# A change to a kernel

A Trainium2 kernel in Tile for eight cores. Each change is traced through the code before it is run; then its result is given, and at the end why.

## The inputs

From the reference program:

~~~python
D_MODEL = 1024
BATCH = 1
SEQ = 1024
DEPTH = 1
HEAD_DIM = 64
MIX_WIDTH = D_MODEL
A_HEADS = (MIX_WIDTH // 2) // HEAD_DIM
A_KV_HEADS = 2
A_GROUP = A_HEADS // A_KV_HEADS
B_HEADS = (MIX_WIDTH // 2) // HEAD_DIM
WINDOW = 128
BLOCK = 128
D_FF = 4 * D_MODEL
EPS = 1e-6
A_Q_W = A_HEADS * HEAD_DIM
A_KV_W = A_KV_HEADS * HEAD_DIM
B_W = B_HEADS * HEAD_DIM
IN_SPLITS = tuple(np.cumsum([A_Q_W, A_KV_W, A_KV_W, B_W, B_W, B_W]).tolist())
IN_WIDTH = A_Q_W + 2 * A_KV_W + 3 * B_W + B_HEADS
kernel_name = "hybrid_swa_sinks_fox_sqrelu"
_drawn_inputs = setup_float32
def setup_float32(seed: int = 0) -> dict:
    key = jax.random.key(0)
    ks = jax.random.split(key, 14)
    f32 = jnp.float32
    x = jax.random.normal(ks[0], (BATCH, SEQ, D_MODEL), f32)
    attn_norm_g = 1.0 + 0.02 * jax.random.normal(ks[1], (D_MODEL,), f32)
    w_in = jax.random.normal(ks[2], (D_MODEL, IN_WIDTH), f32) * D_MODEL ** -0.5
    b_forget = 2.0 + 0.5 * jax.random.normal(ks[3], (B_HEADS,), f32)
    q_norm_a = 1.0 + 0.02 * jax.random.normal(ks[4], (HEAD_DIM,), f32)
    k_norm_a = 1.0 + 0.02 * jax.random.normal(ks[5], (HEAD_DIM,), f32)
    sink_logits = 0.5 * jax.random.normal(ks[6], (A_HEADS,), f32)
    q_norm_b = 1.0 + 0.02 * jax.random.normal(ks[7], (HEAD_DIM,), f32)
    k_norm_b = 1.0 + 0.02 * jax.random.normal(ks[8], (HEAD_DIM,), f32)
    w_out = jax.random.normal(ks[9], (MIX_WIDTH, D_MODEL), f32) * MIX_WIDTH ** -0.5
    mlp_norm_g = 1.0 + 0.02 * jax.random.normal(ks[10], (D_MODEL,), f32)
    w_up = jax.random.normal(ks[11], (D_MODEL, D_FF), f32) * D_MODEL ** -0.5
    w_down = jax.random.normal(ks[12], (D_FF, D_MODEL), f32) * D_FF ** -0.5
    return {"x": x, "attn_norm_g": attn_norm_g, "w_in": w_in, "b_forget": b_forget,
            "q_norm_a": q_norm_a, "k_norm_a": k_norm_a, "sink_logits": sink_logits,
            "q_norm_b": q_norm_b, "k_norm_b": k_norm_b, "w_out": w_out,
            "mlp_norm_g": mlp_norm_g, "w_up": w_up, "w_down": w_down}
def setup_float32(seed=0):
    import zlib
    import numpy as np
    out = dict(_drawn_inputs(seed))
    spreads = {}
    factors = {'attn_norm_g': 4.898,
     'q_norm_a': 8.0,
     'k_norm_a': 8.0,
     'q_norm_b': 8.0,
     'k_norm_b': 8.0,
     'mlp_norm_g': 8.97,
     'sink_logits': 8.0}
    for name, (base, spread) in spreads.items():
        noise = np.random.default_rng([zlib.crc32(name.encode()), seed]).standard_normal(out[name].shape)
        drawn = base * np.exp(spread * noise) if base else spread * noise
        out[name] = __import__('jax').numpy.asarray(drawn.astype(out[name].dtype))
    for name, factor in factors.items():
        out[name] = (out[name] * factor).astype(out[name].dtype)
    return out
def setup_inputs():
    return {k: jnp.asarray(v).astype(jnp.bfloat16) for k, v in setup_float32(0).items()}
~~~

## The kernel

This version passes the check below. Lines that stand in the diff are not repeated here, as marked.

~~~python
import ml_dtypes
import numpy as np
import concourse.bass as bass
import concourse.tile as tile
from concourse import mybir
from concourse.kernels.custom_comms.operand import DstId, get_peer_info, remote_transfer
from concourse.libnrt import PhysicalAddress, logical_to_physical_core_id
F32 = mybir.dt.float32
BF = mybir.dt.bfloat16
FP = mybir.dt.float16
ALU = mybir.AluOpType
ACT = mybir.ActivationFunctionType
AX = mybir.AxisListType
P = 128
NB = 8
GROUPS = [list(range(8))]
NEG = -1.0e30
EPS = 1e-6
MANUAL = {mybir.EngineType.PE, mybir.EngineType.Activation, mybir.EngineType.DVE}
def input_shard_spec():
    return {}
def core_on_chip(arm, r):
    lg = arm.logical - arm.logical % 8 + r
    return PhysicalAddress.from_phys(logical_to_physical_core_id(lg, arm.node_id_4), node_id=arm.node_id_4)
def split_mask(mask):
    bits = [1 << b for b in range(16) if mask >> b & 1]
    n = len(bits) // 8
    return [sum(bits[g * n : (g + 1) * n]) for g in range(8)]
def tables():
    q = np.arange(P)[:, None]
    k = np.arange(P)[None, :]
    ident = np.eye(P, dtype=np.float32)
    causal = np.where(k <= q, 0.0, NEG).astype(np.float32)
    tri = (q <= k).astype(np.float32)
    ones = np.ones((P, P), np.float32)
    cst = np.concatenate([ident, causal, causal.T, tri, ones], 1)
    ab = np.zeros((8, P, 4 * P), np.float32)
    for h in range(8):
        s = 2.0 ** -(h + 1)
        diag = np.where(k <= q, -s * (q - k), NEG)
        prev = np.where(k > q, -s * (q + P - k), NEG)
        ab[h] = np.concatenate([prev, diag, prev.T, diag.T], 1)
    return cst.astype(ml_dtypes.bfloat16), ab.astype(ml_dtypes.bfloat16)
def kernel(tc, ins, outs):
# ... lines 45 to 50 stand in the diff
    x = ins["x"][0]
    w_in = ins["w_in"].rearrange("(c p) e -> p c e", p=P)
    w_out = ins["w_out"]
    w_up = ins["w_up"].rearrange("(c p) e -> p c e", p=P)
    w_down = ins["w_down"].rearrange("(c p) e -> p c e", p=P)
    out = outs[0][0]
    nc.scalar.preload_act_table_set("natural_log_exp_and_others")
    from contextlib import ExitStack
    with ExitStack() as st:
        cp = st.enter_context(tc.sbuf_pool(name="const", bufs=1))
        wp = st.enter_context(tc.sbuf_pool(name="wts", bufs=1))
        sp = st.enter_context(tc.sbuf_pool(name="work", bufs=2))
        ps = st.enter_context(tc.psum_pool(name="ps", bufs=1))
        xlo = wp.tile([P, 4, 1024], BF, name="xlo", tag="xlo")
        xhi = wp.tile([P, 4, 1024], BF, name="xhi", tag="wd1_2")
        xb = [(xlo if i < 4 else xhi)[:, i % 4, :] for i in range(NB)]
        cst = cp.tile([P, 5 * P], BF, name="cst")
# ... lines 68 to 77 stand in the diff
            for g in range(3):
# ... lines 79 to 97 stand in the diff
        sb = cp.tile([P, 2], BF, name="sb")
        for o, n in enumerate(("sink_logits", "b_forget")):
# ... lines 100 to 105 stand in the diff
        xown = cp.tile([P, 1024], BF, name="xown")
        nc.sync.dma_start(
            out=xown[:],
            in_=x.rearrange("(i r a) d -> r i a d", i=8, r=8)[bass.ds(pid_s, 1)].rearrange("o i a d -> (o i) a d"),
        )
        wo = wp.tile([P, 8, 1024], BF, name="wo")
        for j in range(4):
            for z in range(2):
                nc.sync.dma_start(
                    out=wo[64 * z : 64 * z + 64, 2 * j : 2 * j + 2, :],
                    in_=w_out[z * 512 + j * 128 : z * 512 + (j + 1) * 128, :].rearrange("(r p) e -> p r e", p=64),
                )
        wu = [wp.tile([P, 8, 512], BF, name=f"wu{j}", tag=f"wu{j}") for j in range(8)]
        for j in range(8):
            for c in range(0, 8, 2):
                nc.sync.dma_start(
                    out=wu[j][:, c : c + 2, :], in_=w_up[:, c : c + 2, j * 512 : (j + 1) * 512]
                )
        wd = [[wp.tile([P, 8, 512], BF, name=f"wd{h}_{j}", tag=f"wd{h}_{j}") for j in range(4)] for h in range(2)]
        for h in range(2):
            for j in range(4):
                for c in range(0, 8, 2):
                    nc.sync.dma_start(
                        out=wd[h][j][:, c : c + 2, :],
                        in_=w_down[:, j * 8 + c : j * 8 + c + 2, h * 512 : (h + 1) * 512],
                    )
        man = tc.manual_schedule(engines=MANUAL)
        st.enter_context(man)
        epsb = cp.tile([P, 1], F32, name="epsb")
# ... lines 135 to 145 stand in the diff
        idf = cp.tile([P, P], FP, name="idf")
        nc.vector.tensor_copy(idf[:], idb)
        g1f = cp.tile([P, 8], F32, name="g1f")
        nc.vector.tensor_copy(g1f[:], g1[:])
        win = cp.tile([P, 8, 385], FP, name="win", tag="win")
        def scale_win(cs):
            for c in cs:
                if c % 2 == 0:
                    nc.vector.tensor_scalar(
                        out=win[:, c, :], in0=wraw[:, c, 0:385], scalar1=g1f[:, c : c + 1], scalar2=None, op0=ALU.mult
                    )
                else:
                    nc.scalar.activation(
                        out=win[:, c, :], in_=wraw[:, c, 0:385], func=ACT.Copy, scale=g1f[:, c : c + 1]
                    )
        cmask = cst[:, P : 3 * P]
        tro = cp.tile([P, 2 * P], FP, name="tro")
        nc.gpsimd.tensor_copy(tro[:], cst[:, 3 * P : 5 * P])
        tri = tro[:, 0:P]
        ones = tro[:, P : 2 * P]
        sbf = cp.tile([P, 2], F32, name="sbf")
        nc.gpsimd.tensor_copy(sbf[:], sb[:])
        g2f = cp.tile([P, 8], F32, name="g2f")
        nc.gpsimd.tensor_copy(g2f[:], g2[:])
        tsrc = [cp.tile([P, 4, P], FP, name=f"tsrc{i}") for i in range(3)]
        maug = [cp.tile([P, 2, P], FP, name=f"maug{i}") for i in range(2)]
        es = [cp.tile([P, 2], F32, name=f"es{i}") for i in range(2)]
# ... lines 173 to 178 stand in the diff
        spsum = cp.tile([P, 1], F32, name="spsum")
        nc.gpsimd.memset(spsum[:], 0.0)
        recv = [cp.tile([64, 8, P], BF, name=f"recv{h}") for h in range(2)]
        S = {}
        R = {}
        def Tmm(i):
            S[i] = dict(tp=ps.tile([P, 8, P], BF, name="tp", tag="tp"))
            for c in range(8):
# ... lines 187 to 206 stand in the diff
        def J2(i):
            xT, sqx, pj = S[i]["xT"], S[i]["sqx"], S[i]["pj"]
            for c in range(6, 8):
                nc.tensor.matmul(pj[:, 0:385], xT[c], win[:, c, :], start=False, stop=(c == 7))
            for c in range(8):
# ... lines 212 to 259 stand in the diff
            nc.vector.scalar_tensor_tensor(
                out=spl[:], in0=b["z"][:], scalar=0.0, in1=b["a"][:], op0=ALU.min, op1=ALU.subtract
            )
            b["hl"] = hl = sp.tile([P, 4], FP, name="hl", bufs=3)
            nc.vector.tensor_copy(hl[:, 0:1], spl[:])
            nc.vector.tensor_tensor(out=hl[:, 1:2], in0=spl[:], in1=hl[:, 0:1], op=ALU.subtract)
            if i > 0:
                nc.gpsimd.tensor_copy(hl[:, 2:3], spsum[:])
                nc.gpsimd.tensor_tensor(out=hl[:, 3:4], in0=spsum[:], in1=hl[:, 2:3], op=ALU.subtract)
            nc.gpsimd.tensor_tensor(out=spsum[:], in0=spsum[:], in1=spl[:], op=ALU.add)
        def C(i):
            hl = S[i]["hl"]
            c1 = R["acc"][:, 130:131]
            nc.tensor.matmul(c1, tri, hl[:, 0:1], start=True, stop=False)
            nc.tensor.matmul(c1, tri, hl[:, 1:2], start=False, stop=(i == 0))
# ... lines 275 to 280 stand in the diff
            )
            nc.vector.scalar_tensor_tensor(
# ... lines 283 to 298 stand in the diff
            return [blks[a : a + 4] for a in range(0, len(blks), 4)], lo
        def S1(i, between=None):
            t0 = slice(i * P, (i + 1) * P)
            chs, lo = chunks(i)
# ... lines 303 to 322 stand in the diff
                        e = nA + len(bl)
                        nc.tensor.matmul(
                            s[:, (e - 1) * P : e * P], idb, cmask[:, 0:P], start=False, stop=True
                        )
                if nA:
                    nc.vector.reduce_max(mx[:, 3:4], s[:, 0 : nA * P], axis=AX.X)
                if bl:
                    nc.vector.reduce_max(mx[:, ci : ci + 1], s[:, nA * P : (nA + len(bl)) * P], axis=AX.X)
                    mb.append(ci)
                if ci == 0 and between:
                    between()
            mg = maug[i % 2]
            if len(mb) > 1:
                nc.vector.reduce_max(mx[:, mb[0] : mb[0] + 1], mx[:, mb[0] : mb[-1] + 1], axis=AX.X)
            nc.vector.tensor_scalar(
                out=mg[:, 1, 64:65], in0=mx[:, 3:4], scalar1=sbf[:, 0:1], scalar2=-1.0 / 64, op0=ALU.max, op1=ALU.mult
            )
            nc.vector.tensor_scalar(
                out=mg[:, 0, 64:65], in0=mx[:, mb[0] : mb[0] + 1], scalar1=-1.0 / 64, scalar2=None, op0=ALU.mult
            )
            S[i]["mg"] = mg
        def ES(i):
            nc.scalar.activation(
# ... lines 346 to 364 stand in the diff
                        nc.tensor.matmul(
# ... lines 366 to 376 stand in the diff
                S[i]["s2"].append((s, ch))
        def EX(i, ci):
# ... lines 379 to 385 stand in the diff
        def PV(i):
            lo = 0 if i > 0 else 1
            pt = S[i]["p"]
            acc = R["acc"][:, 0:130].rearrange("p (g d) -> p g d", g=2)
            for s in range(lo, 2):
                nc.tensor.matmul(acc[:, 0, :], pt["A", s], vab[:, i - 1 + s, 1, :], start=(s == lo), stop=(s == 1))
            for j in range(i + 1):
                nc.tensor.matmul(acc[:, 1, :], pt["B", j], vab[:, j, 0, :], start=(j == 0), stop=(j == i))
            return acc
        def PN(i, acc):
            den = sp.tile([P, 2], F32, name="den")
            nc.vector.tensor_tensor(out=den[:], in0=acc[:, :, 64], in1=es[i % 2][:], op=ALU.add)
            nc.vector.reciprocal(den[:], den[:])
            mix = sp.tile([P, 2, 64], BF, name="mix")
            nc.vector.tensor_tensor(
                out=mix[:], in0=acc[:, :, 0:64], in1=den[:].unsqueeze(2).broadcast_to([P, 2, 64]), op=ALU.mult
            )
            del S[i]
            return mix
        def OPT(h):
            rT = ps.tile([P, 8, 64], BF, name="rT", tag="tp")
            for r in range(8):
                nc.tensor.transpose(rT[:, r, :], recv[h][:, r, :], idb[0:64, 0:64])
            mT = sp.tile([P, 8, 64], BF, name=f"mT{h}", tag="mT")
            nc.vector.tensor_copy(mT[:], rT[:])
            R["mT", h] = mT
        def OP(h, parts, tag, bufs):
            mT = R["mT", h]
            hs = slice(h * 64, h * 64 + 64)
            n = 8 // parts
            for z in range(parts):
                po = ps.tile([P, n, 64], F32, name="po", tag=tag, bufs=bufs)
                cs = slice(z * n, z * n + n)
                for c in range(n):
                    w = slice((z * n + c) * P, (z * n + c + 1) * P)
                    nc.tensor.matmul(po[:, c, :], xown[:, w], idb[:, hs], start=True, stop=False)
                    for r in range(8):
                        nc.tensor.matmul(po[:, c, :], wo[:, r, w], mT[:, r, :], start=False, stop=(r == 7))
                nc.vector.tensor_tensor(
                    out=R["hT"][:, h, cs, :], in0=po[:], in1=g2f[:, cs].unsqueeze(2).broadcast_to([P, n, 64]),
                    op=ALU.mult,
                )
# ... lines 428 to 434 stand in the diff
                        pu[:, f, :], wu[j][:, c, f * P : (f + 1) * P], R["hT"][:, h, c, :],
                        start=(c == 0), stop=(c == 7),
                    )
            rl = sp.tile([P, 4, 64], F32, name="rl", tag="rl", bufs=2)
            nc.scalar.activation(out=rl[:], in_=pu[:], func=ACT.Relu)
            nc.vector.scalar_tensor_tensor(
                out=R["hid"][:, j, :, h * 64 : h * 64 + 64], in0=pu[:], scalar=0.0, in1=rl[:],
                op0=ALU.max, op1=ALU.mult,
# ... lines 443 to 449 stand in the diff
            ssp = ps.tile([P, 512], F32, name="ssp", tag="acc")
            for c in range(8):
                nc.tensor.matmul(ssp[:, 0:1], R["sqT"][:, c, :], onesb[:], start=(c == 0), stop=(c == 7))
            r2 = sp.tile([P, 1], F32, name="r2")
            nc.vector.tensor_scalar(
                out=r2[:], in0=ssp[:, 0:1], scalar1=1.0 / 1024, scalar2=EPS, op0=ALU.mult, op1=ALU.add
            )
            nc.vector.reciprocal(r2[:], r2[:])
            R["r2"] = r2
        def send(i, acc):
            mix = PN(i, acc)
            h = i // 4
            incs[h] += cc.remote_dma_broadcast_einops(
                recv[h][16 * (i % 4) : 16 * (i % 4) + 16, :, :],
                mix[:].rearrange("p g d -> p (g d)"),
                remote_sem=cc.sems[h],
                rearrange="R (S a) f -> S a R f",
# ... lines 467 to 473 stand in the diff
            with tc.collective(replica_groups=GROUPS, shared_outs=[recv[0][:], recv[1][:]], sems=2) as cc:
                incs = [0, 0]
                Tmm(0)
                Tev(0)
# ... lines 478 to 492 stand in the diff
                        R["un"] += 1
# ... lines 494 to 527 stand in the diff
                        R["x1T"] = mid[:, 1, :].rearrange("p (c t) -> p c t", c=8)
                        R["sqT"] = mid[:, 2, :].rearrange("p (c t) -> p c t", c=8)
# ... lines 530 to 541 stand in the diff
                        S2(s - 3)
                        for ci in range(3):
                            EX(s - 3, ci)
# ... lines 545 to 556 stand in the diff
                        X1()
            tail = R["tail"]
            every = [wp.tile([P, 2, 8, 256], BF, name=f"every{h}", tag=f"wu{h}") for h in range(2)]
            for e in every:
# ... lines 561 to 567 stand in the diff
                            R["hid"][:, fb // 4, fb % 4, :],
                            wd[q // 2][fb // 8][:, fb % 8, (q % 2) * 256 : (q % 2) * 256 + 256],
                            start=(fb == 0), stop=(fb == 31),
                        )
                    yq = tail[:, 1, q * 256 : (q + 1) * 256]
                    nc.vector.scalar_tensor_tensor(
                        out=yq, in0=pd[:, 0:256], scalar=R["r2"][:], in1=tail[:, 0, q * 256 : (q + 1) * 256],
                        op0=ALU.mult, op1=ALU.add,
                    )
                    ev = every[q // 2][:, q % 2]
                    for arm in tc.SwitchCoreId([mybir.EngineType.Pool]):
                        rank = arm.logical % 8
                        base = core_on_chip(arm, 0)
                        peer = get_peer_info(arm.pa, base)
                        masks = split_mask(peer.peer_dma_mask)
                        c2.remote_dma_fused([
                            remote_transfer(
                                dst_ids=[DstId(rid=peer.peer_routing_id, pnc=peer.peer_pid)],
                                dma_engine_mask=masks[i],
                                remote_sem=c2.sems[q].sem,
                                src=yq[16 * i : 16 * i + 16, :],
                                dst=ev[16 * rank : 16 * rank + 16, i, :],
                            )
                            for i in range(8)
                        ])
                        if rank == 0:
                            n = 0
                            for r in range(8):
                                n += bin(get_peer_info(core_on_chip(arm, r), base).peer_dma_mask).count("1")
                            c2.wait_inc(c2.sems[q], n, acquire=[ev])
        ov = out.rearrange("(i p) d -> p i d", i=8)
        for q in range(4):
            nc.sync.dma_start(out=ov[:, :, q * 256 : (q + 1) * 256], in_=every[q // 2][:, q % 2])
~~~

## The check

Each version is built for the chip and then run in the instruction-level simulator with its race detector on. The run must end, and the outputs must be finite and agree with the reference within bounds. A version can fail by a data race, a semaphore race, a deadlock, NaN or inf, wrong values, a read of memory that it has not written, or a refusal by the build. The simulator fills memory that was never written with NaN and refuses most reads of bytes that still belong to an earlier tile. Tile gives a tile its slot at its first write; tiles of one tag take their slots in the order in which the code first writes them, while other ready work may be reordered; a deadlock over slots is found when the kernel is built. The race detector takes semaphore waits and drains, with what follows from them, as order. Queue order serves between TensorE's matmuls and transposes, except in the row-tile case below; on another engine it does not order a compute instruction's write after an earlier compute instruction's read, whatever the distance. It also counts as data races, when nothing orders them, two engines on one PSUM bank and 32-partition quadrant, reads included; two matmuls from different row tiles of one tiling mode into one bank and quadrant; and two Pool instructions in which different Q7 cores both read or both write the same 16 partitions, the cores being counted from each operand's start partition. A wait on an engine's compute instruction covers its earlier compute instructions. Most reads of SBUF or PSUM bytes last written under another tensor's name are refused, padding included.

## Change 1, to the kernel above

~~~diff
--- before.py
+++ after.py
@@ -45,6 +45,7 @@
     nc = tc.nc
     pid_s = nc.sync.partition_id()
     pid_g = nc.gpsimd.partition_id()
+    pid_a = nc.scalar.partition_id()
     cst_np, ab_np = tables()
     cst_d = nc.inline_tensor(cst_np, name="cst_tab")
     ab_d = nc.inline_tensor(ab_np, name="ab_tab")
@@ -68,10 +69,9 @@
         wraw = wp.tile([P, 8, 512], BF, name="wraw", tag="wd1_3")
         g1 = cp.tile([P, 8], BF, name="g1")
         nc.sync.dma_start(out=xb[0], in_=x[0:P, :])
-        nc.sync.dma_start(out=cst[:, 0:P], in_=cst_d[:, 0:P])
-        nc.sync.dma_start(out=g1[:], in_=ins["attn_norm_g"].rearrange("(c p) -> p c", p=P))
-        w_b = ins["w_in"][:, 768:2304].rearrange("(c p) (g h e) -> p c g h e", p=P, g=3, h=8)
-        w_kva = ins["w_in"][:, 512:768].rearrange("(c p) (g h e) -> p c g h e", p=P, g=2, h=2)
+        nc.scalar.dma_start(out=cst[:, 0:P], in_=cst_d[:, 0:P])
+        nc.scalar.dma_start(out=g1[:], in_=ins["attn_norm_g"].rearrange("(c p) -> p c", p=P))
+        nc.gpsimd.dma_start(out=wraw[:, :, 384:385], in_=w_in[:, :, bass.ds(2304 + pid_g, 1)])
         wslot = wraw[:, :, 0:384].rearrange("p c (g u e) -> p c g u e", g=3, u=2)
         for c0 in (0, 4):
             cs = slice(c0, c0 + 4)
@@ -79,19 +79,16 @@
                 nc.sync.dma_start(
                     out=wslot[:, cs, g, 0, :], in_=w_in[:, cs, bass.ds(768 + 512 * g + pid_s * 64, 64)]
                 )
+            nc.scalar.dma_start(out=wslot[:, cs, 0, 1, :], in_=w_in[:, cs, bass.ds(pid_a * 64, 64)])
             for g in range(2):
-                nc.sync.dma_start(
-                    out=wslot[:, cs, 1 + g, 1, :], in_=w_in[:, cs, bass.ds(512 + 128 * g + (pid_s // 4) * 64, 64)]
+                nc.scalar.dma_start(
+                    out=wslot[:, cs, 1 + g, 1, :], in_=w_in[:, cs, bass.ds(512 + 128 * g + (pid_a // 4) * 64, 64)]
                 )
-            nc.sync.dma_start(out=wslot[:, cs, 0, 1, :], in_=w_in[:, cs, bass.ds(pid_s * 64, 64)])
             if c0 == 0:
                 nc.sync.dma_start(out=xb[1], in_=x[P : 2 * P, :])
-                nc.sync.dma_start(out=wraw[:, :, 384:385], in_=w_in[:, :, bass.ds(2304 + pid_s, 1)])
         for i in range(2, NB):
             nc.sync.dma_start(out=xb[i], in_=x[i * P : (i + 1) * P, :])
-        gq = cp.tile([64, 4], BF, name="gq")
-        for o, n in enumerate(("q_norm_b", "q_norm_a", "k_norm_b", "k_norm_a")):
-            nc.gpsimd.dma_start(out=gq[:, o : o + 1], in_=ins[n].rearrange("(p o) -> p o", o=1))
+        gq = cp.tile([P, 4, 64], BF, name="gq")
         nc.gpsimd.dma_start(out=cst[:, P:], in_=cst_d[:, P:])
         abm = cp.tile([P, 4 * P], BF, name="abm")
         nc.gpsimd.dma_start(out=abm[:], in_=ab_d[bass.ds(pid_g, 1), :, :].rearrange("o p f -> (o p) f"))
@@ -100,6 +97,10 @@
             nc.gpsimd.dma_start(
                 out=sb[:, o : o + 1],
                 in_=ins[n][bass.ds(pid_g, 1)].rearrange("(o f) -> o f", o=1).broadcast_to([P, 1]),
+            )
+        for o, n in enumerate(("q_norm_b", "q_norm_a", "k_norm_b", "k_norm_a")):
+            nc.gpsimd.dma_start(
+                out=gq[:, o, :], in_=ins[n].rearrange("(o f) -> o f", o=1).broadcast_to([P, 64])
             )
         g2 = cp.tile([P, 8], BF, name="g2")
         nc.gpsimd.dma_start(out=g2[:], in_=ins["mlp_norm_g"].rearrange("(c p) -> p c", p=P))
@@ -135,11 +136,7 @@
         nc.vector.memset(epsb[:], EPS)
         onesb = cp.tile([P, 1], BF, name="onesb")
         nc.vector.memset(onesb[:], 1.0)
-        kT = cp.tile([P, 2, 1024], FP, name="kT")
-        qT = cp.tile([P, 2, 1024], FP, name="qT")
-        nc.vector.memset(qT[64:67, 0, :], 64.0)
-        nc.vector.memset(qT[64:67, 1, :], 0.0)
-        nc.vector.memset(qT[64:65, 0, :], 0.0)
+        qkT = cp.tile([P, 4, 1024], FP, name="qkT")
         vab = cp.tile([P, NB, 2, 65], BF, name="vab")
         nc.vector.memset(vab[:, :, :, 64:65], 1.0)
         idb = cst[:, 0:P]
@@ -173,6 +170,7 @@
         for i in range(3):
             nc.gpsimd.memset(tsrc[i][:], 0.0)
             nc.gpsimd.memset(tsrc[i][:, 2:4, 64:65], 64.0)
+            nc.gpsimd.memset(tsrc[i][:, 0:1, 65:67], 64.0)
         for i in range(2):
             nc.gpsimd.memset(maug[i][:], 0.0)
             nc.gpsimd.memset(es[i][:], 0.0)
@@ -187,20 +185,16 @@
                 nc.tensor.transpose(S[i]["tp"][:, c, :], xb[i][:, c * P : (c + 1) * P], idb)
         def Tev(i):
             tp = S[i]["tp"]
-            xa = sp.tile([P, 4, P], BF, name="xa", bufs=3)
-            xc = sp.tile([P, 4, P], BF, name="xc", bufs=3)
-            nc.vector.tensor_copy(xa[:], tp[:, 0:4, :])
-            nc.scalar.copy(xc[:], tp[:, 4:8, :])
-            sqa = sp.tile([P, 4, P], BF, name="sqa", bufs=3)
-            sqc = sp.tile([P, 4, P], BF, name="sqc", bufs=3)
-            nc.gpsimd.tensor_tensor(out=sqa[:], in0=xa[:], in1=xa[:], op=ALU.mult)
-            nc.gpsimd.tensor_tensor(out=sqc[:], in0=xc[:], in1=xc[:], op=ALU.mult)
-            S[i].update(
-                xT=[(xa if c < 4 else xc)[:, c % 4, :] for c in range(8)],
-                sqx=[(sqa if c < 4 else sqc)[:, c % 4, :] for c in range(8)],
-            )
+            xT = sp.tile([P, 8, P], BF, name="xT", bufs=2)
+            if i < 2:
+                nc.vector.tensor_copy(xT[:], tp[:])
+            else:
+                nc.scalar.copy(xT[:], tp[:])
+            sqx = sp.tile([P, 8, P], BF, name="sqx", bufs=2)
+            nc.gpsimd.tensor_tensor(out=sqx[:], in0=xT[:], in1=xT[:], op=ALU.mult)
+            S[i].update(xT=[xT[:, c, :] for c in range(8)], sqx=[sqx[:, c, :] for c in range(8)])
         def J1(i):
-            pj = ps.tile([P, 512], F32, name="pj", tag="pj", bufs=2)
+            pj = ps.tile([P, 512], F32, name="pj", tag="pj")
             S[i]["pj"] = pj
             for c in range(6):
                 nc.tensor.matmul(pj[:, 0:385], S[i]["xT"][c], win[:, c, :], start=(c == 0), stop=False)
@@ -212,48 +206,50 @@
                 nc.tensor.matmul(pj[:, 400:401], sqx[c], onesb[:], start=(c == 0), stop=(c == 7))
         def N1(i):
             b = S[i]
-            pj = b["pj"]
+            b["pjs"] = pj = sp.tile([P, 401], F32, name="pjs")
+            nc.scalar.copy(pj[:], b["pj"][:, 0:401])
             b["r"] = r = sp.tile([P, 1], F32, name="r")
             nc.scalar.activation(out=r[:], in_=pj[:, 400:401], func=ACT.Ln, scale=1.0 / 1024, bias=epsb[:])
+            b["sq"] = sq = sp.tile([P, 256], F32, name="sq", bufs=1)
+            nc.scalar.activation(out=sq[:], in_=pj[:, 0:256], func=ACT.Square)
+            nc.scalar.activation(out=r[:], in_=r[:], func=ACT.Exp, scale=-0.5)
+            b["pg"] = pg = sp.tile([P, 256], F32, name="pg", bufs=1)
+            nc.gpsimd.tensor_tensor(out=pg[:], in0=pj[:, 0:256], in1=gain[:], op=ALU.mult)
+            nc.gpsimd.tensor_scalar(
+                out=vab[:, i, :, 0:64], in0=pj[:, 256:384].rearrange("p (g d) -> p g d", g=2),
+                scalar1=r[:], scalar2=None, op0=ALU.mult,
+            )
+        def N2(i):
+            b = S[i]
+            pj = b["pjs"]
             b["v"] = v = sp.tile([P, 1], F32, name="v")
             nc.vector.tensor_scalar(
                 out=v[:], in0=pj[:, 400:401], scalar1=64 * EPS / 1024, scalar2=64 * EPS * EPS,
                 op0=ALU.mult, op1=ALU.add,
             )
-            b["sq"] = sq = sp.tile([P, 256], F32, name="sq")
-            nc.scalar.activation(out=sq[:], in_=pj[:, 0:256], func=ACT.Square)
-            nc.scalar.activation(out=r[:], in_=r[:], func=ACT.Exp, scale=-0.5)
-        def N2(i):
-            b = S[i]
             b["rs"] = rs = sp.tile([P, 4], F32, name="rs")
             nc.vector.tensor_reduce(
                 out=rs[:], in_=b["sq"][:].rearrange("p (g d) -> p g d", g=4), axis=AX.X, op=ALU.add
             )
             b["z"] = z = sp.tile([P, 1], F32, name="z")
             nc.vector.tensor_scalar(
-                out=z[:], in0=b["pj"][:, 384:385], scalar1=b["r"][:], scalar2=sbf[:, 1:2], op0=ALU.mult, op1=ALU.add
+                out=z[:], in0=pj[:, 384:385], scalar1=b["r"][:], scalar2=sbf[:, 1:2], op0=ALU.mult, op1=ALU.add
             )
         def N3(i):
             b = S[i]
             rs = b["rs"]
             nc.scalar.activation(out=rs[:], in_=rs[:], func=ACT.Ln, bias=b["v"][:])
+            b["a"] = a = sp.tile([P, 1], F32, name="a")
+            nc.scalar.activation(out=a[:], in_=b["z"][:], func=ACT.Abs)
             nc.scalar.activation(out=rs[:], in_=rs[:], func=ACT.Exp, scale=-0.5)
+            nc.scalar.activation(out=a[:], in_=a[:], func=ACT.Exp, scale=-1.0)
+            nc.scalar.activation(out=a[:], in_=a[:], func=ACT.Ln, bias=1.0)
             nc.vector.tensor_tensor(
                 out=tsrc[i % 3][:, :, 0:64],
-                in0=b["pj"][:, 0:256].rearrange("p (g d) -> p g d", g=4),
+                in0=b["pg"][:].rearrange("p (g d) -> p g d", g=4),
                 in1=rs[:].unsqueeze(2).broadcast_to([P, 4, 64]),
                 op=ALU.mult,
             )
-        def N4(i):
-            b = S[i]
-            b["a"] = a = sp.tile([P, 1], F32, name="a")
-            nc.scalar.activation(out=a[:], in_=b["z"][:], func=ACT.Abs)
-            nc.scalar.activation(out=a[:], in_=a[:], func=ACT.Exp, scale=-1.0)
-            nc.scalar.activation(
-                out=vab[:, i, :, 0:64], in_=b["pj"][:, 256:384].rearrange("p (g d) -> p g d", g=2),
-                func=ACT.Copy, scale=b["r"][:],
-            )
-            nc.scalar.activation(out=a[:], in_=a[:], func=ACT.Ln, bias=1.0)
         def N5(i):
             b = S[i]
             spl = sp.tile([P, 1], F32, name="spl")
@@ -275,6 +271,8 @@
             if i > 0:
                 nc.tensor.matmul(c1, ones, hl[:, 2:3], start=False, stop=False)
                 nc.tensor.matmul(c1, ones, hl[:, 3:4], start=False, stop=True)
+        def CE(i):
+            c1 = R["acc"][:, 130:131]
             ts = tsrc[i % 3]
             nc.vector.tensor_scalar(
                 out=ts[:, 2, 65:66], in0=c1, scalar1=-1.0 / 64, scalar2=None, op0=ALU.mult
@@ -283,16 +281,12 @@
                 out=ts[:, 2, 66:67], in0=c1, scalar=-1.0 / 64, in1=ts[:, 2, 65:66], op0=ALU.mult, op1=ALU.subtract
             )
         def Q(i):
-            t0 = slice(i * P, (i + 1) * P)
             ts = tsrc[i % 3]
-            tq = R["tqm"]
+            R["tq"] = tq = ps.tile([P, 4, P], FP, name="tq", tag="tq")
             for s in range(4):
                 nc.tensor.transpose(tq[:, s, :], ts[:, s, :], idf[:])
-            nc.vector.tensor_copy(kT[0:67, :, t0], tq[0:67, 2:4, :])
-            for s in range(2):
-                nc.scalar.activation(
-                    out=qT[0:64, s, t0], in_=tq[0:64, s, :], func=ACT.Copy, scale=R["gqf"][:, s : s + 1]
-                )
+        def QE(i):
+            nc.vector.tensor_copy(qkT[0:67, :, i * P : (i + 1) * P], R["tq"][0:67, :, :])
         def chunks(i):
             lo = 0 if i > 0 else 1
             blks = [("A", s) for s in range(lo, 2)] + [("B", j) for j in range(i + 1)]
@@ -303,20 +297,20 @@
             mx = sp.tile([P, 4], F32, name="mx")
             mb = []
             for ci, ch in enumerate(chs):
-                s = ps.tile([P, 512], F32, name="s", tag="s", bufs=3)
+                s = ps.tile([P, 512], F32, name="s", tag="s", bufs=4)
                 nA = sum(1 for t, _ in ch if t == "A")
                 bl = [j for t, j in ch if t == "B"]
                 if nA:
                     a0 = (i - 1 + lo) * P
                     nc.tensor.matmul(s[:, 0 : nA * P], idb, abm[:, lo * P : 2 * P], start=True, stop=False)
                     nc.tensor.matmul(
-                        s[:, 0 : nA * P], qT[0:67, 1, t0], kT[0:67, 1, a0 : (i + 1) * P], start=False, stop=True
+                        s[:, 0 : nA * P], qkT[0:67, 1, t0], qkT[0:67, 3, a0 : (i + 1) * P], start=False, stop=True
                     )
                 if bl:
                     b0, b1 = bl[0], bl[-1]
                     has_d = b1 == i
                     nc.tensor.matmul(
-                        s[:, nA * P : (nA + len(bl)) * P], qT[0:67, 0, t0], kT[0:67, 0, b0 * P : (b1 + 1) * P],
+                        s[:, nA * P : (nA + len(bl)) * P], qkT[0:67, 0, t0], qkT[0:67, 2, b0 * P : (b1 + 1) * P],
                         start=True, stop=not has_d,
                     )
                     if has_d:
@@ -346,19 +340,21 @@
                 out=es[i % 2][:, 0:1], in_=maug[i % 2][:, 1, 64:65], func=ACT.Exp, scale=64.0, bias=sbf[:, 0:1]
             )
         def M(i):
-            t0 = slice(i * P, (i + 1) * P)
             mg = maug[i % 2]
-            tm = R["tqm"][:, 4:6, :]
             for s in range(2):
-                nc.tensor.transpose(tm[:, s, :], mg[:, s, :], idf[:])
-            nc.vector.tensor_copy(qT[64:65, :, t0], tm[64:65, :, :])
+                nc.tensor.matmul(R["acc"][:, 256 + s * P : 384 + s * P], mg[:, s, :], idf[:], start=True, stop=True)
+        def ME(i):
+            nc.vector.tensor_copy(
+                qkT[64:65, 0:2, i * P : (i + 1) * P],
+                R["acc"][64:65, 256:512].rearrange("p (s t) -> p s t", s=2),
+            )
         def S2(i):
             t0 = slice(i * P, (i + 1) * P)
             chs, lo = chunks(i)
             S[i]["p"] = {}
             S[i]["s2"] = []
             for ci, ch in enumerate(chs):
-                s = ps.tile([P, 4, P], F32, name="s2", tag="s", bufs=3)
+                s = ps.tile([P, 4, P], F32, name="s2", tag="s", bufs=4)
                 for b, (t, j) in enumerate(ch):
                     if t == "A":
                         kb = i - 1 + j
@@ -366,11 +362,11 @@
                             s[:, b, :], idb, abm[:, (2 + j) * P : (3 + j) * P], start=True, stop=False
                         )
                         nc.tensor.matmul(
-                            s[:, b, :], kT[0:67, 1, kb * P : (kb + 1) * P], qT[0:67, 1, t0], start=False, stop=True
+                            s[:, b, :], qkT[0:67, 3, kb * P : (kb + 1) * P], qkT[0:67, 1, t0], start=False, stop=True
                         )
                     else:
                         nc.tensor.matmul(
-                            s[:, b, :], kT[0:67, 0, j * P : (j + 1) * P], qT[0:67, 0, t0], start=True, stop=(j < i)
+                            s[:, b, :], qkT[0:67, 2, j * P : (j + 1) * P], qkT[0:67, 0, t0], start=True, stop=(j < i)
                         )
                         if j == i:
                             nc.tensor.matmul(s[:, b, :], idb, cmask[:, P : 2 * P], start=False, stop=True)
@@ -379,7 +375,7 @@
             if i < 0 or ci >= len(S[i]["s2"]):
                 return
             s, ch = S[i]["s2"][ci]
-            p = sp.tile([P, 4, P], BF, name="p", bufs=6)
+            p = sp.tile([P, 4, P], BF, name="p", bufs=5)
             nc.scalar.activation(out=p[:, 0 : len(ch), :], in_=s[:, 0 : len(ch), :], func=ACT.Exp)
             for b, tj in enumerate(ch):
                 S[i]["p"][tj] = p[:, b, :]
@@ -428,7 +424,7 @@
                 nc.scalar.copy(R["x1T"][:, cs, hs], po[:])
                 nc.scalar.activation(out=R["sqT"][:, cs, hs], in_=po[:], func=ACT.Square)
         def U(h, j, tag):
-            pu = ps.tile([P, 4, 64], F32, name="pu", tag=tag, bufs=2 if tag == "pj" else 1)
+            pu = ps.tile([P, 4, 64], F32, name="pu", tag=tag)
             for f in range(4):
                 for c in range(8):
                     nc.tensor.matmul(
@@ -443,7 +439,7 @@
             )
         def X1():
             R["tail"] = tail = wp.tile([P, 8, 1024], BF, name="tail", tag="wo")
-            xt = ps.tile([P, 8, P], BF, name="xt", tag="tqm")
+            xt = ps.tile([P, 8, P], BF, name="xt", tag="tq")
             for c in range(8):
                 nc.tensor.transpose(xt[:, c, :], R["x1T"][:, c, :], idb)
             nc.vector.tensor_copy(tail[:, 0, :], xt[:].rearrange("p c d -> p (c d)"))
@@ -467,7 +463,7 @@
             )
             if i in (3, 7):
                 cc.wait_inc(cc.sems[h], incs[h], acquire=[recv[h][:]])
-        utags = ["pj", "pj"]
+        utags = ["pj", "tp"]
         def U0(j):
             U(0, j, utags[j % 2])
         if True:
@@ -478,15 +474,15 @@
                 scale_win(range(4))
                 Tmm(1)
                 Tev(1)
-                gqf = cp.tile([64, 2], F32, name="gqf")
+                gain = cp.tile([P, 256], F32, name="gain")
+                nc.gpsimd.memset(gain[:, 128:256], 1.0)
                 nc.vector.scalar_tensor_tensor(
-                    out=gqf[:], in0=gq[:, 0:2], scalar=8.0, in1=gq[:, 2:4], op0=ALU.mult, op1=ALU.mult
+                    out=gain[:, 0:128].rearrange("p (g d) -> p g d", g=2),
+                    in0=gq[:, 0:2, :], scalar=8.0, in1=gq[:, 2:4, :], op0=ALU.mult, op1=ALU.mult,
                 )
-                R["gqf"] = gqf
                 scale_win(range(4, 8))
                 def banks():
                     R["acc"] = ps.tile([P, 512], F32, name="acc", tag="acc")
-                    R["tqm"] = ps.tile([P, 6, P], FP, name="tqm", tag="tqm")
                 def fill(n):
                     for _ in range(n):
                         U0(R["un"])
@@ -494,34 +490,36 @@
                 R["un"] = 0
                 ok = lambda i: 0 <= i < NB
                 for s in range(12):
-                    if s < 11:
-                        banks()
+                    banks()
                     if ok(s):
                         J1(s)
+                        J2(s)
+                    if ok(s - 1):
+                        N3(s - 1)
+                        N5(s - 1)
+                    if ok(s - 3):
+                        ES(s - 3)
+                    if ok(s):
+                        N1(s)
+                    if s >= 9:
+                        fill(1)
                     if ok(s - 4):
                         acc = PV(s - 4)
-                    if ok(s - 1):
-                        N3(s - 1)
-                        N4(s - 1)
+                    if ok(s - 2):
+                        C(s - 2)
+                    if ok(s - 3):
+                        M(s - 3)
+                    if ok(s - 2):
+                        CE(s - 2)
+                    if ok(s - 3):
+                        ME(s - 3)
                     if ok(s - 4):
                         send(s - 4, acc)
                     if s == 11:
                         break
-                    if ok(s - 1):
-                        N5(s - 1)
-                    if ok(s - 3):
-                        ES(s - 3)
-                    if ok(s):
-                        J2(s)
-                        N1(s)
-                    if ok(s - 2):
-                        C(s - 2)
-                    if s >= 9:
-                        fill(1)
-                    if ok(s - 3):
-                        M(s - 3)
                     if s + 2 < NB:
                         Tmm(s + 2)
+                        Tev(s + 2)
                     if s == 7:
                         mid = cp.tile([P, 3, 1024], BF, name="mid", tag="win")
                         R["hT"] = mid[:, 0, :].rearrange("p (h c t) -> p h c t", h=2, c=8)
@@ -530,12 +528,12 @@
                         R["hid"] = wp.tile([P, 8, 4, P], BF, name="hid", tag="xlo")
                     if s == 8:
                         OPT(0)
+                    if ok(s - 2):
+                        Q(s - 2)
                     if ok(s):
                         N2(s)
-                    if s + 2 < NB:
-                        Tev(s + 2)
                     if ok(s - 2):
-                        Q(s - 2)
+                        QE(s - 2)
                     if s >= 9:
                         fill(1)
                     if ok(s - 3):
@@ -545,12 +543,12 @@
                     if s == 8:
                         OP(0, 1, "tp", 1)
                     if ok(s - 2):
-                        S1(s - 2)
+                        S1(s - 2, None)
                     if s >= 9:
                         fill(1)
                 fill(8 - R["un"])
                 OPT(1)
-                OP(1, 2, "s", 3)
+                OP(1, 2, "s", 4)
                 for j in range(8):
                     U(1, j, utags[j % 2])
                     if j == 2:
@@ -561,7 +559,7 @@
                 nc.gpsimd.memset(e[:], 0.0)
             with tc.collective(replica_groups=GROUPS, shared_outs=[e[:] for e in every], sems=4) as c2:
                 for q in range(4):
-                    pd = ps.tile([P, 512], F32, name="pd", tag="s", bufs=3)
+                    pd = ps.tile([P, 512], F32, name="pd", tag="s", bufs=4)
                     for fb in range(32):
                         nc.tensor.matmul(
                             pd[:, 0:256],
~~~

### Trace

1. Hunks in diff order.
   - `pid_a` is added. `cst[:, 0:P]`, `g1`, the q-A slot and the kv-A slots of `wraw` move to the scalar queue. The forget column `wraw[:, :, 384:385]` moves to gpsimd.
   - `gq` becomes [P,4,64], broadcast from DRAM.
   - `kT` and `qT` become one `qkT` [P,4,1024]. The qT memsets go, and `tsrc[:, 0:1, 65:67]` gets 64.
   - `Tev` uses one `xT` and one `sqx`, bufs=2. PSUM tag `pj` drops to one buffer.
   - `N1` copies `pj[:, 0:401]` to SBUF `pjs`. Square, `pg` (times `gain`) and the vab write move there, the last two onto gpsimd. `N4` disappears into `N1` and `N3`.
   - `C` is split into `C`/`CE`, `Q` into `Q`/`QE`, `M` into `M`/`ME`. `M` now uses plain matmuls into `acc[:, 256:512]`.
   - Tag `s` goes to 4 buffers, `p` to 5, tag `tqm` becomes `tq`, and `utags` becomes `pj`/`tp`.
   - `gqf` becomes `gain` [P,256]. The main loop is reordered.

2. DMA hunk. Per half, scalar fills g=0,u=1 and g=1,2 with u=1, while sync fills the u=0 slots for g=0..2. Together these are columns 0:384 for chunks 0:4 and 4:8, and gpsimd fills column 384. `scale_win` reads 0:385 of each chunk, and every byte has a writer. SP, ACT and Pool may all issue plain DMAs, and none of these casts. This closes.

3. PSUM banks. Before: tp 1, pj 2, acc 1, tqm 1, s 3, which is 8. After: tp 1, pj 1, acc 1, tq 1, s 4, which is 8. `tq` is 4*128*2 = 1024 bytes, and `xt` in the same tag is 2048 bytes, one bank. `po` with tag `tp` is 8*64*4 = 2048 bytes. This closes.

4. SBUF. xa, xc, sqa, sqc took 4*3*1024 = 12288 bytes; xT and sqx take 2*2*2048 = 8192. `pjs` adds 2*1604, about 3.3 KiB padded. sq plus pg equal the former two sq buffers. `p` gives back 1024. `gq` and `gain` add about 1.5 KiB. The net is about zero, and qkT equals kT plus qT.

5. Does merging q and k change the augmented rows? Before: qT rows 65,66 were 64 in slot 0, row 64 was 0 in both q slots and slot 1 rows 65,66 were 0. Now tsrc slot 0 columns 65:67 hold 64, column 64 of slots 0 and 1 holds 0, and slots 2,3 column 64 hold 64. After transpose these are the same rows. `CE` then writes slot 2 columns 65 and 66 as before. `QE(i)` runs in step i+2 before `S1(i)`, and `ME(i)` writes row 64 in step i+3 before `S2(i)`. `QE` at step i+3 writes block i+1 only. This closes.

6. Does `M` disturb `acc`? Step 4 on PE: PV(0) closes its two groups in columns 0:130, C(2) closes column 130, M(1) closes 256:384 and 384:512. Each `start=True` clears bits and not data, as the Trainium skill's PSUM page states, and no group is open across another's start. `CE`, `ME` and `PN` read only after M in program order, and the next PE write goes to a new `acc` tile that waits for release. `ME` reads row 64, the product of mg column 64 with the identity. This closes.

7. Gain. `gain[:, 0:128]` is 8*q*k gain for q-B then q-A; 128:256 is 1.0 from gpsimd. `pg` covers slots qB, qA, kB, kA in that order, and `rs` comes from `sq` of the ungained values. The gain is about 512 and normalized q about 1/8 per element, so fp16 holds the product. This closes.

8. Slot order. xT: Tev(2) in step 0 needs slot 0, whose readers J1(0), J2(0) and the gpsimd square come before it. In step 5, Tev(7) takes the slot of xT(5), read by J2(5) in that step. pg has one buffer: pg(5) is read by N3(5) in step 6 before N1(6) writes it. sq has one: N2(5) reads it in step 5. pj has one: J1(6) waits for the copy in N1(5), which needs nothing from step 6. `p`: at most three chunks live per block (10 blocks at i=7, in 4, 4, 2), and PV(i) precedes EX(i+1). `s`: three s2 tiles against four buffers. No cycle appears.

9. Which bytes of `pj` exist when `N1` copies them? At s=0, `pj = ps.tile([P, 512], F32, ...)` takes the single pj bank. The writers are `nc.tensor.matmul(pj[:, 0:385], ...)` for c=0..5 in J1 and c=6,7 in J2, and `nc.tensor.matmul(pj[:, 400:401], sqx[c], onesb[:], ...)`. The hunk prints J1 whole, and J2 is complete across listing and hunk. The columns written are 0..384 and 400. Columns 385..399, fifteen fp32 per partition, are written by nothing.

10. The new reader is `nc.scalar.copy(pj[:], b["pj"][:, 0:401])` with `pjs` [P,401]. It reads columns 0..400 in one contiguous access, which includes 385..399. Could an earlier owner have filled them? The tag `pj` is used only by J1 and later by `U` at s>=9, so at s=0 that bank has no earlier contents. `start=True` clears written-bits over the bank and writes no data. The matmul sets bits only for the columns it addresses. The gap therefore holds never-written PSUM.

11. Did the old code read the gap? It read `pj[:, 400:401]`, 0:256, 256:384 and 384:385 directly, never 385..399. The copy is thus a new access, not an inherited one.

12. Does the gap matter downstream? N1 and N2 read pjs columns 0:256, 256:384, 384:385 and 400:401 only, so the stale values reach no output and wrong values would not follow. The check itself can fault a read of memory that the kernel has not written. The read occurs on ACT at s=0, unconditionally.

13. Remaining places. vab from gpsimd reads `pjs` and `r`, both SBUF, so Pool touches no PSUM. `sqx` on Pool reads SBUF `xT`. `ES(s-3)` writes es[(s-3)%2] while PN(s-4) reads the other parity. At s=11 the new `banks()` gives PV(7) its own acc, freed before `ssp`. These close.

14. Weighing. The space, order and value suspicions close. The contiguous copy of columns 0:401 reads columns 385 to 399 that no instruction writes, on every schedule, in the first trip. The forecast is a refused read of unwritten PSUM in `N1(0)`. A NaN report from the same cells would be the alternative symptom.

Verdict before the run: it reads memory that it has not written, or goes out of bounds (chance of passing: 8 in 100).

### Result

The version read memory that it had not written, or went out of bounds.

~~~text
concourse.bass_interp.WorkerFailure: Worker process crashed during simulation: 1 (exit code 1), 2 (exit code 1), 3 (exit code 1), 4 (exit code 1), 5 (exit code 1), 6 (exit code 1), 8 (exit code 1)
Worker 1 raised RuntimeError: Attempt to read data for psum tensor pj_330 (id: 3) accessed memory that's partially uninitialized
(The other workers' errors are in this exception's `raised`, and on stderr.)
~~~

## Trying a fix

Steps 9 and 10 found this fault: the refused PSUM tensor `pj_330` is a `pj` tile, and `nc.scalar.copy(pj[:], b["pj"][:, 0:401])` crosses its unwritten columns 385 to 399. A repair must copy only columns 0:385 and 400:401; splitting the copy leaves the matmuls unchanged.

~~~diff
--- before.py
+++ after.py
@@ -208,5 +208,6 @@
             b = S[i]
             b["pjs"] = pj = sp.tile([P, 401], F32, name="pjs")
-            nc.scalar.copy(pj[:], b["pj"][:, 0:401])
+            nc.scalar.copy(pj[:, 0:385], b["pj"][:, 0:385])
+            nc.scalar.copy(pj[:, 400:401], b["pj"][:, 400:401])
             b["r"] = r = sp.tile([P, 1], F32, name="r")
             nc.scalar.activation(out=r[:], in_=pj[:, 400:401], func=ACT.Ln, scale=1.0 / 1024, bias=epsb[:])
~~~

Both copies read only columns that J1 and J2 wrote, and no later line reads columns 385 to 399 of `pjs`. The tile sizes and the eight PSUM banks stay as they were, and both copies precede the release of the single `pj` slot. The remaining risk is a fault in the reordered loop or in the partial writes of `acc`, hidden because the run stopped early; the printed order shows none. Chance of passing: 84 in 100.

The patched version passed the check.

The run confirms that with the gap left out of both copies the read of unwritten PSUM is gone, and that no second fault stood behind it in the simulator; the patched version was not run on a chip. The patch cures the fault and gives up the single contiguous copy. "A repair must copy only columns 0:385 and 400:401" is too strong: the sum could also be written beside column 384.

## Why change 1 failed

The deciding rule, that a read of unwritten memory can fail the run, stands in the check's description. That `start=True` clears bits and writes no data is in the Trainium skill's PSUM page, so no matmul here fills the gap.

The version before the change read columns 0:256, 256:384, 384:385 and 400:401 separately, which kept the gap untouched.

On a chip (not run) the fifteen stale values would land in `pjs` columns that no printed line reads, so only the checker objects.

The trace in hindsight. The forecast was right, by the right cause. Steps 9 and 10 decided it, and both hold.

Step 1 is wrong in one place: Square does not move to `N1`. It stood there already; its source becomes `pjs`, and its tile `sq` goes to one buffer.

Step 8 on slots rests on the printed order. The failing version reached the simulation, so it was built, with its space and its slots. The patched version leaves the tiles, slots and loop order of steps 3 to 8 alone and passed, so those doubts are settled for the simulator.

To carry over. When separate narrow reads of a PSUM tile are merged into one contiguous copy, list the columns that earlier instructions wrote and compare them with the copied range, gaps between groups included.
